# A change to a kernel

A Trainium2 kernel in Tile. Each change is traced through the code before it is run; then its result is given, and at the end why.

## The reference

~~~python
import jax, jax.numpy as jnp
from jax import lax
import numpy as np
D_MODEL = 1024
BATCH = 1
SEQ = 512
DEPTH = 2
N_MIXERS = 2
FOURIER_GROUPS = 4
FOURIER_GROUP_DIM = D_MODEL // FOURIER_GROUPS
RET_HEADS = 4
RET_QK_DIM = D_MODEL // RET_HEADS
RET_V_DIM = 2 * RET_QK_DIM
RET_CHUNK = 128
ROPE_BASE = 10000.0
D_FF = -(-8 * D_MODEL // (3 * 256)) * 256
EPS = 1e-6
kernel_name = "hybrid_fourier_retention_adaln_encoder"
def rmsnorm(x, g):
    xf = x.astype(jnp.float32)
    y = xf * lax.rsqrt(jnp.mean(xf * xf, axis=-1, keepdims=True) + EPS)
    return (y * g.astype(jnp.float32)).astype(x.dtype)
def modulate(h, shift, scale):
    return h * (1.0 + scale[:, None, :]) + shift[:, None, :]
def fourier_mixer(h, w_o):
    B, S, D = h.shape
    hg = h.astype(jnp.float32).reshape(B, S, FOURIER_GROUPS, FOURIER_GROUP_DIM)
    f = jnp.fft.fftn(hg, axes=(1, 3), norm="ortho").real.astype(h.dtype)
    return f.reshape(B, S, D) @ w_o
def rotary(x, pos):
    half = x.shape[-1] // 2
    inv_freq = ROPE_BASE ** (-jnp.arange(half, dtype=jnp.float32) / half)
    ang = pos[:, None] * inv_freq[None, :]
    cos, sin = jnp.cos(ang), jnp.sin(ang)
    x1, x2 = x[..., :half], x[..., half:]
    return jnp.concatenate([x1 * cos - x2 * sin, x1 * sin + x2 * cos], axis=-1)
def chunk_retention(q, k, v, log_gamma, inclusive):
    B, H, S, dk = q.shape
    dv = v.shape[-1]
    C = RET_CHUNK
    N = S // C
    to_chunks = lambda a: jnp.moveaxis(a.reshape(B, H, N, C, a.shape[-1]), 2, 0)
    qc, kc, vc = to_chunks(q), to_chunks(k), to_chunks(v)
    t = jnp.arange(C)
    diff = t[:, None] - t[None, :]
    mask = (diff >= 0) if inclusive else (diff > 0)
    lg = log_gamma.astype(jnp.float32)[:, None, None]
    dmask = jnp.where(mask, jnp.exp(jnp.where(mask, diff, 0).astype(jnp.float32) * lg), 0.0)
    tf = t.astype(jnp.float32)[None, :, None]
    q_decay = jnp.exp((tf + 1.0) * lg)
    k_decay = jnp.exp((C - 1.0 - tf) * lg)
    chunk_decay = jnp.exp(C * lg)
    def step(R, xs):
        qb, kb, vb = xs
        scores = jnp.einsum('bhtd,bhsd->bhts', qb, kb) * dmask
        inner = jnp.einsum('bhts,bhsv->bhtv', scores, vb)
        cross = jnp.einsum('bhtd,bhdv->bhtv', qb, R) * q_decay
        R = R * chunk_decay + jnp.einsum('bhsd,bhsv->bhdv', kb * k_decay, vb)
        return R, inner + cross
    R0 = jnp.zeros((B, H, dk, dv), jnp.float32)
    _, out = lax.scan(step, R0, (qc, kc, vc))
    return jnp.moveaxis(out, 0, 2).reshape(B, H, S, dv)
def retention_mixer(h, w_in, w_out, log_g_fwd, log_g_bwd):
    B, S, _ = h.shape
    H, dk, dv = RET_HEADS, RET_QK_DIM, RET_V_DIM
    proj = h @ w_in
    q, k, v, g = jnp.split(proj, [H * dk, 2 * H * dk, 2 * H * dk + H * dv], axis=-1)
    heads = lambda a, d: a.astype(jnp.float32).reshape(B, S, H, d).transpose(0, 2, 1, 3)
    pos = jnp.arange(S, dtype=jnp.float32)
    q = rotary(heads(q, dk), pos)
    k = rotary(heads(k, dk), pos) * (dk ** -0.5)
    v = heads(v, dv)
    y_fwd = chunk_retention(q, k, v, log_g_fwd, True)
    flip = lambda a: jnp.flip(a, axis=2)
    y_bwd = flip(chunk_retention(flip(q), flip(k), flip(v), log_g_bwd, False))
    y = y_fwd + y_bwd
    mu = jnp.mean(y, axis=-1, keepdims=True)
    var = jnp.mean(jnp.square(y - mu), axis=-1, keepdims=True)
    y = (y - mu) * lax.rsqrt(var + EPS)
    y = y.transpose(0, 2, 1, 3).reshape(B, S, H * dv).astype(h.dtype)
    return (jax.nn.silu(g) * y) @ w_out
def swiglu(h, w_in, w_out):
    gate, up = jnp.split(h @ w_in, 2, axis=-1)
    return (jax.nn.silu(gate) * up) @ w_out
def setup_inputs(seed: int = 0) -> dict:
    key = jax.random.key(seed)
    ks = jax.random.split(key, 14)
    D, F = D_MODEL, D_FF
    n_four = len(range(0, DEPTH, N_MIXERS))
    n_ret = len(range(1, DEPTH, N_MIXERS))
    ret_in_w = 2 * RET_HEADS * RET_QK_DIM + 2 * RET_HEADS * RET_V_DIM
    ret_v_w = RET_HEADS * RET_V_DIM
    nrm = lambda k, shape, s: jax.random.normal(k, shape, jnp.float32) * s
    return {
        "x": nrm(ks[0], (BATCH, SEQ, D), 1.0),
        "c": nrm(ks[1], (BATCH, D), 1.0),
        "w_ada": nrm(ks[2], (DEPTH, D, 6 * D), 0.5 * D ** -0.5),
        "b_ada": nrm(ks[3], (DEPTH, 6 * D), 0.01),
        "norm_mix_g": 1.0 + nrm(ks[4], (DEPTH, D), 0.02),
        "norm_ffn_g": 1.0 + nrm(ks[5], (DEPTH, D), 0.02),
        "w_fourier_out": nrm(ks[6], (n_four, D, D), D ** -0.5),
        "w_ret_in": nrm(ks[7], (n_ret, D, ret_in_w), D ** -0.5),
        "w_ret_out": nrm(ks[8], (n_ret, ret_v_w, D), ret_v_w ** -0.5),
        "w_ffn_in": nrm(ks[9], (DEPTH, D, 2 * F), D ** -0.5),
        "w_ffn_out": nrm(ks[10], (DEPTH, F, D), F ** -0.5),
        "final_norm_g": 1.0 + nrm(ks[11], (D,), 0.02),
        "w_ada_final": nrm(ks[12], (D, 2 * D), 0.5 * D ** -0.5),
        "b_ada_final": nrm(ks[13], (2 * D,), 0.01),
    }
def reference(x, c, w_ada, b_ada, norm_mix_g, norm_ffn_g, w_fourier_out, w_ret_in, w_ret_out,
              w_ffn_in, w_ffn_out, final_norm_g, w_ada_final, b_ada_final):
    hidx = jnp.arange(RET_HEADS, dtype=jnp.float32)
    log_g_fwd = jnp.log1p(-jnp.exp2(-5.0 - hidx))
    log_g_bwd = jnp.flip(log_g_fwd)
    c_act = jax.nn.silu(c)
    for i in range(DEPTH):
        mod = c_act @ w_ada[i] + b_ada[i]
        sh1, sc1, g1, sh2, sc2, g2 = jnp.split(mod, 6, axis=-1)
        h = modulate(rmsnorm(x, norm_mix_g[i]), sh1, sc1)
        j = i // N_MIXERS
        if i % N_MIXERS == 0:
            m = fourier_mixer(h, w_fourier_out[j])
        else:
            m = retention_mixer(h, w_ret_in[j], w_ret_out[j], log_g_fwd, log_g_bwd)
        x = x + g1[:, None, :] * m
        h = modulate(rmsnorm(x, norm_ffn_g[i]), sh2, sc2)
        x = x + g2[:, None, :] * swiglu(h, w_ffn_in[i], w_ffn_out[i])
    shf, scf = jnp.split(c_act @ w_ada_final + b_ada_final, 2, axis=-1)
    return modulate(rmsnorm(x, final_norm_g), shf, scf)
_drawn_inputs = setup_inputs
def setup_inputs(seed=0):
    import zlib
    import numpy as np
    out = dict(_drawn_inputs(seed))
    spreads = {}
    factors = {'b_ada': 3.445,
     'norm_mix_g': 6.683,
     'norm_ffn_g': 6.915,
     'final_norm_g': 2.977,
     'b_ada_final': 4.284}
    for name, (base, spread) in spreads.items():
        noise = np.random.default_rng([zlib.crc32(name.encode()), seed]).standard_normal(out[name].shape)
        drawn = base * np.exp(spread * noise) if base else spread * noise
        out[name] = __import__('jax').numpy.asarray(drawn.astype(out[name].dtype))
    for name, factor in factors.items():
        out[name] = (out[name] * factor).astype(out[name].dtype)
    return out
~~~

## The kernel

This version passes the check below. Parts that the changes do not touch are left out, as marked.

~~~python
import math
import numpy as np
import concourse.bass as bass
import concourse.tile as tile
from concourse import mybir
from concourse._compat import with_exitstack
from concourse.masks import make_identity
F32 = mybir.dt.float32
F32R = mybir.dt.float32r
I32 = mybir.dt.int32
AF = mybir.ActivationFunctionType
ALU = mybir.AluOpType
P = 128
D = 1024
S = 512
DEPTH = 2
H = 4
DK = 256
DV = 512
FF = 2816
EPS = 1e-6
NT = S // P
ND = D // P
UNITS = FF // 256
SCALES = [(0, 1), (0, 4), (1, 1), (1, 4), (2, 1)]
VECTORS = SCALES + [(i, ch) for i in range(DEPTH) for ch in (0, 2, 3, 5)] + [(2, 0)]
FFN_SUPER = [(0, 3), (3, 2), (5, 2), (7, 2), (9, 2)]
FFN_AFTER = {3: [0], 5: [1], 7: [2], 10: [3, 4]}
MASK_W = 896
LOOK = 4
LOADS = 4
SUMS = 2
URGENT = 500
def _plan():
    plan = {}
    def put(name, w, layer, k0, nk, c0, nc):
        plan[name] = (w, layer, k0, nk, c0, nc)
# ... lines 38 to 47 left out
        for ch in range(6):
            for q in range(ND):
                put(("ada", i, ch, q), "w_ada", i, None, None, 1024 * ch + P * q, P)
    for ch in range(2):
# ... lines 52 to 63 left out
def _packed(inputs):
# ... lines 65 to 69 left out
    for name, (w, layer, k0, nk, c0, nc) in _plan().items():
        src = inputs[w] if layer is None else inputs[w][layer]
        if k0 is None:
            b = src[:, c0 : c0 + nc].T
        else:
            b = src[k0 * P : (k0 + nk) * P, c0 : c0 + nc].reshape(nk, P, nc).transpose(1, 0, 2)
        lst = parts.setdefault(w, [])
        where[name] = (w, len(lst))
        lst.append(b.reshape(P, D))
    return {w: np.stack(v) for w, v in parts.items()}, where
def _tables():
    t = np.arange(S // 2)
    ang = 2 * np.pi * ((t[:, None] * np.arange(S // 2 + 1)[None, :]) % S) / S
    cos = np.cos(ang)
    cos[0, 1::2] = 0
    seq = np.concatenate([cos, np.zeros((S // 2, 1)), np.sin(ang)[:, : S // 2]], axis=1)
    g = D // 4
    d = np.arange(g)
    ang = 2 * np.pi * ((d[:, None] * d[None, :]) % g) / g
    scale = 1.0 / math.sqrt(S * g)
    cos = np.cos(ang) * scale
    ch = np.concatenate([cos[:, :P], cos[:, P : P + 1], cos[:, 1:P], np.sin(ang[:, :P]) * scale], axis=1)
    half = DK // 2
    f32 = np.float32
    inv = f32(10000.0) ** (-np.arange(half, dtype=f32) / f32(half))
    a = (np.arange(S, dtype=f32)[None, :] * inv.astype(f32)[:, None]).astype(np.float64)
    rot = np.concatenate([np.cos(a), np.sin(a)], axis=1)
    lgf = np.log1p(-np.exp2(-5.0 - np.arange(H)))
    lgb = lgf[::-1]
    diff = np.arange(MASK_W)[None, :] - (S - P) - np.arange(P)[:, None]
    mask = [
        np.where(diff >= 0, np.exp(np.maximum(diff, 0) * lgf[h]), np.exp(np.maximum(-diff, 0) * lgb[h])) * DK**-0.5
        for h in range(H)
    ]
    def rows(x):
        return x.reshape(-1, P, x.shape[1]).transpose(1, 0, 2).reshape(P, -1)
    return {
        "t_seq": rows(seq).astype(f32),
        "t_ch": rows(ch).astype(f32),
        "t_rot": rot.astype(f32),
        "t_mask": np.concatenate(mask, axis=1).astype(f32),
    }
class InOrder:
    def __init__(self, tc, *engines):
        self.tc, self.before = tc, dict.fromkeys(engines)
    def __enter__(self):
        self.known = len(self.tc.nc.cur_bb.bb.instructions)
    def __exit__(self, *_):
        order = mybir.DependencyInfo(mybir.DependencyClass.NoSync, mybir.DependencyReason.DATA)
        for i in self.tc.nc.cur_bb.bb.instructions[self.known :]:
            if i.engine in self.before:
                last = self.before[i.engine]
                if last is not None:
                    self.tc.add_manual_dep(i, last, order, reason="in order")
                self.before[i.engine] = i.name
@with_exitstack
def trunk(ctx, tc, A, where, out):
    nc = tc.nc
    pool = lambda name, bufs, **kw: ctx.enter_context(tc.tile_pool(name=name, bufs=bufs, **kw))
# ... lines 129 to 139 left out
    RS = -8192.0
    def ps():
        return psum.tile([P, 512], F32, name="ps")
    def t2k():
        return tmp.tile([P, 512], F32, name="t2k")
    def t4k(dtype=F32):
        return big.tile([P, D], dtype, name="t4k")
    def held(tag, dtype=F32R):
        return hpool.tile([P, D], dtype, name=tag)
    def tok(m):
        return slice(m * P, (m + 1) * P)
    def half(n):
        return slice(n * 512, (n + 1) * 512)
    def f32(ap):
        return ap.bitcast(F32)
    def k2(t):
        return t.rearrange("p (k c) -> p k c", k=2)
    def k4(t):
        return t.rearrange("p (k c) -> p k c", k=4)
    def split(dst_h, dst_l, src, low=None):
        nc.scalar.copy(out=dst_h, in_=src)
        (low or nc.vector).tensor_tensor(out=dst_l, in0=src, in1=f32(dst_h), op=ALU.subtract)
    def mm3(o, a, b, first, last, **kw):
        (ah, al), (bh, bl) = a, b
        nc.tensor.matmul(o, ah, bh, start=first, stop=False, **kw)
        nc.tensor.matmul(o, ah, bl, start=False, stop=False, **kw)
        nc.tensor.matmul(o, al, bh, start=False, stop=last, **kw)
    def rsqrt_steps(columns, ys):
        ys += [small.tile([P, 1], F32, name=f"rs_y{n}") for n in range(len(columns))]
        us = [small.tile([P, 1], F32, name=f"rs_u{n}") for n in range(len(columns))]
        every = list(zip(columns, ys, us))
        for m, y, u in every:
# ... lines 172 to 174 left out
            )
        yield
        s = 1.0
        for _ in range(3):
            for m, y, u in every:
                nc.vector.scalar_tensor_tensor(out=u, in0=y, scalar=m, in1=y, op0=ALU.mult, op1=ALU.mult)
            yield
            for m, y, u in every:
                nc.vector.scalar_tensor_tensor(
                    out=y, in0=u, scalar=-3.0 * s * s, in1=y, op0=ALU.add, op1=ALU.mult
                )
            yield
            s = -2.0 * s**3
        assert s == RS
    def rsqrt_of(columns):
        ys = []
        for _ in rsqrt_steps(columns, ys):
            pass
        return ys
    def guarded(v, scale):
        m = small.tile([P, 1], F32, name="rs_m")
        nc.vector.tensor_scalar(out=m, in0=v, scalar1=scale, scalar2=EPS, op0=ALU.mult, op1=ALU.add)
        return m
    c_act = const.tile([P, D], F32, name="c_act")
    vectors = const.tile([P, 20 * ND], F32, name="vectors")
    c_cols, gains, bias = vectors[:, 0:ND], vectors[:, ND : 6 * ND], vectors[:, 6 * ND :]
    scratch = pool("scratch", 1, space=bass.MemoryType.DRAM)
    def spot(n, dtype=F32):
        return xpool.tile([P, D], dtype, name=f"x{n}")
    x = [spot(n) for n in range(4)]
    def xt(j):
        return x[j // 2][:, half(j % 2)]
    ident = const.tile([P, P], F32, name="ident")
    warm = small.tile([P, 1], F32, name="warm")
# ... lines 209 to 211 left out
    one = const.tile([1, S // 2], F32R, name="one")
    program = []
    def add(fn, *needs):
        program.append((needs, fn))
    steps, at, fresh = [], {}, []
    state = {"step": 0, "load": 0, "piece": 0}
    loads, ready, mods, low_on, opening, wide = {}, {}, {}, {}, set(), set()
    closing, shares = [], {(0, 1): 2, (0, 0): 2, (0, 3): 4, (0, 4): 4}
    def pieces_of(step):
        if step[0] == "ada" or len(step) != 5:
            return [step]
        kind, i, u, tag, _ = step
        if (kind, i, u) in opening:
            ks = {"1": [(0, 0)], "2": [(1, 0)], "7": [(0, 1), (1, 1)]}
        else:
            ks = {"1": [(0, 0)], "2": [(1, 0), (0, 1)], "6": [(1, 1)]}
        return [(kind, i, u, k, s) for k, s in ks.get(tag, [])]
    def issue(upto):
        while state["load"] < min(upto, len(fresh)):
            name = fresh[state["load"]]
            w, n = where[name]
            if name[:3] in wide and name[4] == 1:
                t = t4k()
            elif name[:3] == ("ada", 0, 1) and name[3] >= 4:
                t = highs.tile([P, D], F32, name="high")
            elif name[:3] == ("ada", 0, 0) and name[3] < 4:
                t = lows.tile([P, D], F32, name="low")
            else:
                t = raws.tile([P, D], F32, name="raw")
            nc.sync.dma_start(out=t, in_=A[w][n])
            loads[name] = t
            state["load"] += 1
    def high_low(raw, on=None):
        h = highs.tile([P, D], F32R, name="high")
        low = lows.tile([P, D], F32R, name="low")
        split(h, low, raw, on)
        return h, low
    def use_next():
        step = steps[state["step"]]
        state["step"] += 1
        state["piece"] += len(pieces_of(step))
        issue(state["piece"] + LOADS)
        if step[0] == "ada":
            conditioning(step, loads.pop(step))
        elif len(step) == 5:
            ready[step] = combined(step)
        else:
            h, low = (k2(t) for t in high_low(loads.pop(step), low_on.get(step)))
            ready[step] = [(h[:, k, :], low[:, k, :]) for k in range(2)]
    def combined(step):
        kind, i, u, tag, _ = step
        r = lambda k, s: loads[kind, i, u, k, s]
        def minus(dst, p, q, eng=nc.gpsimd):
            eng.tensor_tensor(out=dst, in0=p, in1=q, op=ALU.subtract)
        if tag == "1":
            o = high_low(r(0, 0), low_on.get(step))
        elif tag == "2":
            o = high_low(r(1, 0), low_on.get(step))
            if (kind, i, u) not in opening:
                minus(r(0, 0), r(0, 1), r(0, 0))
        elif tag == "7":
            if (kind, i, u) in opening:
                minus(r(0, 0), r(0, 1), r(0, 0))
                minus(r(0, 1), r(1, 1), r(0, 1))
            o = high_low(loads.pop((kind, i, u, 0, 1)))
        elif tag == "6":
            t2 = comb.tile([P, D], F32, name="t2")
            minus(t2, r(1, 1), r(0, 0))
            minus(r(1, 0), r(1, 0), t2)
            o = high_low(t2, low_on.get(step))
            if (kind, i, u) not in opening:
                minus(r(0, 1), r(1, 1), r(0, 1))
        else:
            o = high_low(loads.pop((kind, i, u, *{"5": (0, 0), "3": (1, 1), "4": (1, 0)}[tag])))
        return k4(o[0]), k4(o[1])
    def settle(key, q=ND - 1):
        last = at["ada", *key, q]
        while state["step"] <= last:
            use_next()
        closed()
    def run():
        for needs, fn in program:
            if needs:
                upto = max(at[n] for n in needs) + 1 + LOOK
                while state["step"] < min(upto, len(steps)):
                    use_next()
            fn(*[ready.pop(n) for n in needs])
    def conditioning(step, t):
        _, i, ch, q = step
        n = i * 6 + ch
        if q == 0:
            mods[i, ch] = const.tile([P, ND], F32, name=f"mod{n}")
        v = mods[i, ch]
        nc.vector.scalar_tensor_tensor(
            out=t, in0=t, scalar=1.0, in1=c_act, op0=ALU.mult, op1=ALU.mult, accum_out=v[:, q : q + 1]
        )
        closed()
        size = shares.get((i, ch), ND)
        if (q + 1) % size == 0:
            closing.append((i, ch, q + 1 - size, q))
    def closed():
        if not closing:
            return
        i, ch, first, q = closing.pop()
        v = mods[i, ch][:, first : q + 1]
        cols = lambda n: slice(n * ND + first, n * ND + q + 1)
        nc.vector.tensor_tensor(out=v, in0=v, in1=bias[:, cols(VECTORS.index((i, ch)))], op=ALU.add)
        if (i, ch) in SCALES:
            nc.vector.tensor_tensor(out=v, in0=v, in1=gains[:, cols(SCALES.index((i, ch)))], op=ALU.mult)
    def part(t):
        return slice(t * 256, (t + 1) * 256)
    class Norm:
        def __init__(self, i, sc, sh):
            self.key = (i, sc), (i, sh)
            self.turned, self.mean, self.r = {}, {}, {}
            self.start()
        def sums(self, t, j):
            for c in range(2):
                if j in (0, 4, 7):
                    self.turned[t, c] = ps()
                o = self.turned[t, c]
                nc.tensor.transpose(o[:, tok(j % 4)], xt(j)[:, part(t)][:, tok(c)], ident)
                if j not in (3, 6, 7):
                    continue
                cols = slice(0 if j < 7 else 384, 512 if j != 6 else 384)
                ss = small.tile([P, 1], F32, name=f"ss{c}{j}")
                with tc.high_priority(offset=URGENT):
                    nc.scalar.activation(out=o[:, cols], in_=o[:, cols], func=AF.Square, accum_out=ss)
                    if j == 3:
                        nc.vector.tensor_scalar(out=ss, in0=ss, scalar1=1.0 / D, scalar2=EPS, op0=ALU.mult, op1=ALU.add)
                    else:
                        nc.vector.scalar_tensor_tensor(
                            out=ss, in0=ss, scalar=1.0 / D, in1=self.mean[t, c], op0=ALU.mult, op1=ALU.add
                        )
                self.mean[t, c] = ss
        def rate(self, t):
            o = ps()
            self.r[t] = o[:, 0:256]
            with tc.high_priority(offset=URGENT):
                for c, r in enumerate(rsqrt_of([self.mean[t, c] for c in range(2)])):
                    nc.tensor.transpose(o[:, tok(c)], r.broadcast_to([P, P]), ident)
        def spread(self, t, k):
            for key in self.key:
                settle(key, 4 * k + 3)
            with tc.high_priority(offset=URGENT):
                self.half(t, k)
        def scale(self, t):
            self.rate(t)
            for k in range(2):
                self.spread(t, k)
        def modulated(self, t, j, dst):
            sc, sh = (mods[k][:, j : j + 1] for k in self.key)
            nc.vector.scalar_tensor_tensor(
                out=dst, in0=xt(j)[:, part(t)], scalar=sc, in1=self.r[t], op0=ALU.mult, op1=ALU.mult
            )
            nc.scalar.activation(out=dst, in_=dst, func=AF.Identity, bias=sh)
    class Quarters(Norm):
        TAGS = {"1": 0, "2": 1, "6": 2, "3": 3, "7": 4, "5": 5, "4": 6}
        def start(self):
            self.h, self.l, self.q = {}, {}, {}
        def half(self, t, k):
# ... lines 373 to 375 left out
            def parts(tag, src):
                n = self.TAGS[tag]
                h, low = held(f"a{n}"), held(f"a{n + 7}")
                split(h, low, src)
                self.h[tag], self.l[tag] = k4(h), k4(low)
            def combine(dst, p, q, op):
                nc.vector.tensor_tensor(out=dst, in0=p, in1=q, op=op)
# ... lines 383 to 385 left out
            elif k == 0:
                a11 = self.q[0, 0]
                combine(a11, a11, q, ALU.subtract)
                parts("7", a11)
            else:
                a11, a12, a21 = (self.q.pop(n) for n in ((0, 0), (0, 1), (1, 0)))
                combine(a11, q, a11, ALU.subtract)
                parts("6", a11)
# ... lines 394 to 398 left out
        def op(self, t):
            return self.h[t], self.l[t]
    class Final(Norm):
        def start(self):
            pass
        def half(self, t, k):
            for j in range(4 * k, 4 * k + 4, 2):
                y = t2k()
                for i in range(2):
                    self.modulated(t, j + i, y[:, part(i)])
                nc.sync.dma_start(out=out[j * P : (j + 2) * P, part(t)].rearrange("(k p) t -> p k t", p=P), in_=k2(y))
    def add_gated(key, j, sl, o):
        nc.vector.scalar_tensor_tensor(
            out=xt(j)[:, sl], in0=o, scalar=mods[key][:, j : j + 1], in1=xt(j)[:, sl], op0=ALU.mult, op1=ALU.add
        )
    def out_product(a, names, key, tail, ns=range(2)):
        last = 2 * len(names[0]) - 1
        for n in ns:
            banks = []
            for i, name in enumerate(names[n]):
                def act(w, n=n, i=i, banks=banks):
                    if i == 0:
                        banks += [ps() for _ in range(4)]
                    if 2 * i + 1 == last:
                        settle(key)
                    for j in range(4):
                        for k, b in enumerate(w):
                            kt = 2 * i + k
                            mm3(banks[j], [t[:, tok(j)] for t in b], a(kt), kt == 0, kt == last)
                        if 2 * i + 1 == last:
                            add_gated(key, 4 * n + j, slice(0, S), banks[j])
                add(act, name)
                if tail:
                    tail.pop(0)()
    def out_product_last(a, names, key, following, ns=range(2)):
        w, squared = {}, []
        def act(t, n, *pieces):
            if t == 0:
                w[n] = [b for piece in pieces for b in piece]
                if n == ns[0]:
                    settle(key)
                    made["norm"] = following()
            nxt = made["norm"]
            if ns[0] == n:
                squared.extend((t, j) for j in range(4 * n))
            for c in range(4):
                j = 4 * n + c
                o = ps()[:, 0:256]
                for k, b in enumerate(w[n]):
                    first, last = k == 0, k == len(w[n]) - 1
                    b, m = [p[:, tok(c)] for p in b], [p[:, part(t)] for p in a(k)]
                    mm3(o, b, m, first, last)
                with tc.high_priority(offset=URGENT):
                    add_gated(key, j, part(t), o)
                squared.append((t, j))
                while len(squared) > SUMS:
                    nxt.sums(*squared.pop(0))
                if (t, j) == (1, 3 if ns[0] == 0 else 6):
                    nxt.rate(0)
                    nxt.spread(0, 0)
                    if ns[0] == 0:
                        nxt.spread(0, 1)
        for t in range(2):
            for n in ns:
                add(lambda *p, t=t, n=n: act(t, n, *p), *(names[n] if t == 0 else ()))
    def last_sums():
        for j in range(ND - SUMS, ND):
            made["norm"].sums(1, j)
    made = {}
    def fourier():
        hs = S // 2
        f = []
        def front():
            tab, xin, cs = [], {}, []
            nc.sync.dma_start(out=vectors, in_=A["vectors"])
            for n in range(2):
                o = ps()
                for j in range(4):
                    nc.tensor.transpose(o[:, tok(j)], c_cols[:, 4 * n + j : 4 * n + j + 1].broadcast_to([P, P]), ident)
                cs.append(o)
            for p in range(2):
                for m in (p, p + 2):
# ... lines 481 to 483 left out
                nc.sync.dma_start(out=t, in_=A["t_seq"][:, p * (S + 2) : (p + 1) * (S + 2)])
                tab.append(t)
            issue(12)
            cht = held("a13", F32)
            nc.sync.dma_start(out=cht[:, 0 : 6 * P], in_=A["t_ch"])
            ch = cht[:, 0 : 6 * P].rearrange("p (k c) -> p k c", k=2)
            banks = {}
            def turn(m):
                for k in range(2):
# ... lines 493 to 495 left out
                    for i in range(2):
# ... lines 497 to 499 left out
                        elif m == 2:
                            nc.scalar.copy(out=dst[:, :, hs : hs + 1], in_=src[:, :, 0:1])
                            nc.scalar.copy(out=dst[:, :, S - P + 1 : S], in_=src[:, :, P - 1 : 0 : -1])
                        else:
                            nc.scalar.copy(out=dst[:, :, hs + 1 : hs + 1 + P], in_=src[:, :, ::-1])
            tabs, means, e, o, eh, el, oh, ol = ([] for _ in range(8))
            halves = [half(n) for n in range(2)]
            for p in range(2):
                th, tl = (held(f"a{2 * p + n}")[:, 0 : S + 2] for n in range(2))
                nc.gpsimd.tensor_scalar(out=th, in0=tab[p], scalar1=1.0, scalar2=0.0, op0=ALU.mult, op1=ALU.add)
                nc.gpsimd.tensor_tensor(out=tl, in0=tab[p], in1=f32(th), op=ALU.subtract)
                tabs.append((th, tl))
                for n, v in enumerate((eh, el, oh, ol)):
                    v.append(held(f"a{4 + 4 * p + n}"))
                e.append(t4k())
                o.append(t4k())
            def squares(p):
                means.append([])
                for m, junk in ((p, el[p]), (p + 2, ol[p])):
                    ss = small.tile([P, 1], F32, name=f"ss{m}")
                    nc.scalar.activation(out=junk, in_=xin[m], func=AF.Square, accum_out=ss)
                    means[p].append(ss)
            def fold(p, c):
                nc.vector.scalar_tensor_tensor(
                    out=e[p][:, c], in0=xin[p][:, c], scalar=rs[0], in1=o[p][:, c], op0=ALU.mult, op1=ALU.add
                )
                nc.scalar.copy(out=eh[p][:, c], in_=e[p][:, c])
                yield
                nc.vector.scalar_tensor_tensor(
                    out=o[p][:, c], in0=xin[p][:, c], scalar=rs[0], in1=o[p][:, c], op0=ALU.mult, op1=ALU.subtract
                )
                nc.scalar.copy(out=oh[p][:, c], in_=o[p][:, c])
                yield
            def scaled(p):
                for c in halves:
                    nc.vector.tensor_scalar(
                        out=o[p][:, c], in0=xin[p + 2][:, c], scalar1=rs[1], scalar2=None, op0=ALU.mult
                    )
            def lows_of(p):
                for c in halves:
                    nc.vector.tensor_tensor(out=el[p][:, c], in0=e[p][:, c], in1=f32(eh[p][:, c]), op=ALU.subtract)
                    nc.gpsimd.tensor_tensor(out=ol[p][:, c], in0=o[p][:, c], in1=f32(oh[p][:, c]), op=ALU.subtract)
                    yield
            with InOrder(tc, mybir.EngineType.Activation):
                for n in range(2):
                    nc.scalar.activation(out=one[:, n::2], in_=ident[0:1, :], func=AF.Copy, scale=0.0, bias=float(n))
                nc.vector.tensor_scalar(out=gains, in0=gains, scalar1=1.0 / RS, scalar2=None, op0=ALU.mult)
                scales = bias[:, 0 : len(SCALES) * ND]
                nc.vector.tensor_scalar(out=scales, in0=scales, scalar1=1.0, scalar2=None, op0=ALU.add)
                squares(0)
                for n, c in enumerate(cs):
                    nc.scalar.activation(out=c_act[:, half(n)], in_=c, func=AF.Silu)
                rs = rsqrt_of([guarded(m, 1.0 / D) for m in means[0]])
                squares(1)
                scaled(0)
                for c in halves:
                    for _ in fold(0, c):
                        pass
                more = []
                parts = rsqrt_steps([guarded(m, 1.0 / D) for m in means[1]], more)
                for todo in (range(2), lows_of(0), range(3)):
                    for _ in todo:
                        next(parts, None)
                rs = more
                scaled(1)
                for c in halves:
                    for _ in fold(1, c):
                        pass
                for _ in lows_of(1):
                    pass
            pairs = [
                (((eh[p], el[p]), 0, hs + 2, 0), ((oh[p], ol[p]), hs, hs, hs + 2), tabs[p]) for p in range(2)
            ]
            for p, (even, odd, tabs) in enumerate(pairs):
                for d in range(ND):
                    if p == 0:
                        banks[d] = ps()
                    for t, c, w, at in (even, odd):
                        mm3(
                            banks[d][:, c : c + w], [v[:, tok(d)] for v in t], [v[:, at : at + w] for v in tabs],
                            p == c == 0, p == 1, skip_group_check=True,
                        )
                    if p == 0:
                        for v in odd[0]:
                            nc.tensor.matmul(
                                banks[d][:, 0:hs], v[0:1, tok(d)], one, start=False, stop=False, skip_group_check=True
                            )
            a, sines = [], []
            for g in range(4):
                settle((0, 1), min(2 * g + 2, ND - 1))
                t = k2(held(f"a{g}", F32))
                for k in range(2):
                    d = 2 * g + k
                    nc.scalar.mul(out=t[:, k, :], in_=banks[d], mul=mods[0, 1][:, d : d + 1])
                a.append(t)
                if g % 2 == 0:
                    o = k2(ps())
                for k in range(2):
                    nc.tensor.matmul(o[:, g % 2, :], ch[:, k, 2 * P :], t[:, k, hs:S], start=k == 0, stop=k == 1)
                if g % 2 == 0:
                    continue
                q = k2(t2k())
                nc.scalar.copy(out=q, in_=o)
                nc.gpsimd.memset(q[:, :, 0:1], 0.0)
                sines += [q[:, i, :] for i in range(2)]
                turn(g // 2)
                turn(2 + g // 2)
            made.update(ch=ch, a=a, sines=sines)
        def halves_of(g):
            ch, a, q = made["ch"], made["a"][g], made["sines"][g]
            tiles = []
            for i in range(2):
                o = ps()
                for k in range(2):
                    nc.tensor.matmul(
                        o[:, 0 : hs + 1], ch[:, k, tok(i)], a[:, k, 0 : hs + 1], start=k == 0, stop=k == 1
                    )
                tiles.append((o, t2k(), k2(held(f"a{4 + 2 * g + i}"))))
            yield
            for (o, t, p), signs in zip(tiles, ((ALU.subtract, ALU.add), (ALU.add, ALU.subtract))):
                nc.scalar.copy(out=t[:, hs : hs + 1], in_=o[:, hs : hs + 1])
                nc.vector.tensor_tensor(out=t[:, 0:hs], in0=o[:, 0:hs], in1=q, op=signs[0])
                nc.vector.tensor_tensor(
                    out=t[:, hs + 1 : S], in0=o[:, hs - 1 : 0 : -1], in1=q[:, hs - 1 : 0 : -1], op=signs[1]
                )
                nc.scalar.copy(out=p[:, 0, :], in_=t)
            yield
            for o, t, p in tiles:
                nc.vector.tensor_tensor(out=p[:, 1, :], in0=t, in1=f32(p[:, 0, :]), op=ALU.subtract)
                f.append((p[:, 0, :], p[:, 1, :]))
        going, order = [], InOrder(tc, mybir.EngineType.DVE)
        def stage(g):
            if g < 4:
                settle((0, 0), 2 * g)
            with tc.high_priority(offset=URGENT):
                for it in going[: max(g - 1, 0)]:
                    next(it, None)
            if g < 4:
                settle((0, 0), min(2 * g + 2, ND - 1))
                a = made["a"][g]
                nc.vector.scalar_tensor_tensor(
                    out=a[:, :, 0], in0=mods[0, 0][:, 2 * g : 2 * g + 2], scalar=float(S), in1=a[:, :, 0],
                    op0=ALU.mult, op1=ALU.add,
                )
                going.append(halves_of(g))
                next(going[g])
            with tc.high_priority(offset=URGENT):
                for it in going[max(g - 1, 0) : g]:
                    next(it, None)
        def ordered(fn, *args):
            with order:
                fn(*args)
        add(lambda: ordered(front))
        names = [[("wo", n, g) for g in range(4)] for n in range(2)]
        for n in names:
            for name in n:
                low_on[name] = nc.gpsimd
        stages = [lambda g=g: add(lambda: ordered(stage, g)) for g in range(6)]
        for st in stages[:3]:
            st()
        out_product(lambda k: f[k], names, (0, 2), stages[3:], ns=[0])
        out_product_last(lambda k: f[k], names, (0, 2), lambda: Quarters(0, 4, 3), ns=[1])
    class Unit:
        def __init__(self, kind, i, u, quarter, turned=False, urgent=0):
            self.key, self.quarter, self.turned, self.urgent = (kind, i, u), quarter, turned, urgent
        def p(self, tag):
            add(lambda w: self.product(tag, w), (*self.key, tag, 0))
        def ps(self, tags):
            for tag in tags:
                self.p(tag)
        def product(self, tag, w):
            norm = made["norm"]
            if tag in "127":
                self.__dict__["xwz"["127".index(tag)]] = ps()
            o = {"1": "x", "2": "w", "6": "x", "7": "z", "5": "x", "3": "x", "4": "z"}[tag]
            o = self.__dict__[o]
            for j in range(2):
                for k in range(4):
                    a = [t[:, k, tok(j) if self.turned else slice(0, 256)] for t in norm.op(tag)]
                    b = [t[:, k, slice(0, 256) if self.turned else tok(j)] for t in w]
                    if not self.turned:
                        a, b = b, a
                    mm3(
                        o[:, j * 256 : (j + 1) * 256], a, b, tag in "127" and j == k == 0, k == 3, skip_group_check=True,
                    )
            copies = {"1": "c11", "6": "c21", "5": "c22"}
            plus = {"2": "c11", "5": "c22", "4": "c21"}
            with tc.high_priority(offset=URGENT):
                if tag in copies:
                    t = t2k()
                    nc.scalar.copy(out=t, in_=o)
                    self.__dict__[copies[tag]] = t
                if tag in plus:
                    t = self.__dict__[plus[tag]]
                    nc.vector.tensor_tensor(out=t, in0=t, in1=self.z if tag == "5" else o, op=ALU.add)
            if tag in "2534":
                t, c, done = {"2": (0, 0, "c11"), "5": (1, 1, "c22"), "3": (0, 1, "x"), "4": (1, 0, "c21")}[tag]
                with tc.high_priority(offset=self.urgent):
                    self.quarter(t, c, self.__dict__[done], tag == "3")
    def first_units(u0, u1, u2, channels=False):
        for u in (u0, u1, u2):
            opening.add(u.key)
            for t in ("126" if u is u0 else "1" if u is u1 else "2"):
                low_on[(*u.key, t, 0)] = nc.gpsimd
        wide.add(u1.key)
        spread = lambda t, k: add(lambda: made["norm"].spread(t, k))
        u0.p("1")
        if channels:
            add(last_sums)
            u1.p("1")
            add(lambda: made["norm"].rate(1))
            spread(1, 0)
            u2.p("1")
# ... lines 713 to 716 left out
            u2.p("2")
        else:
            add(last_sums)
            u0.p("2")
            u1.p("1")
            add(lambda: made["norm"].scale(1))
            u1.p("2")
            u2.ps("12")
# ... lines 725 to 727 left out
    def swiglu(hid):
        c = {}
        def quarter(t, s, a, in_psum):
            if s == 0:
                nc.scalar.activation(out=a, in_=a, func=AF.Silu)
            c[t, s] = a
            if not c.keys() >= {(t, 0), (t, 1)}:
                return
            sg, up = c[t, 0], c[t, 1]
# ... lines 737 to 745 left out
    def ffn(i, following):
        hid, tail = [], []
        units = [Unit("fi", i, u, swiglu(hid)) for u in range(UNITS)]
        def drain():
            if tail:
                tail.pop(0)()
        def out_of(s):
            u0, nu = FFN_SUPER[s]
            names = [[("fo", i, u, n) for u in range(u0, u0 + nu)] for n in range(2)]
            a = lambda k: hid[2 * u0 + k]
            if s + 1 < len(FFN_SUPER):
                out_product(a, names, (i, 5), tail)
            else:
                out_product_last(a, names, (i, 5), following)
        first_units(*units[:3], channels=i == 0)
        for n in range(1, UNITS):
# ... lines 762 to 768 left out
            elif n > 2:
# ... lines 770 to 773 left out
                u.ps("675")
            tail.extend([lambda u=u: u.p("3"), lambda u=u: u.p("4")])
            for s in FFN_AFTER.get(n, []):
                out_of(s)
    def retention(i, following):
        r, tail, banks = {}, [], {}
        turns = lambda h, *ms: add(lambda: [turn(m, h) for m in ms])
        def drain():
            if tail:
                tail.pop(0)()
        def keep_x():
            for n in range(4):
                r["x", n] = scratch.tile([P, D], F32, name=f"keep{n}")
                nc.sync.dma_start(out=r["x", n], in_=x[n])
        def load_rot(n):
            r["rot"] = k2(spot(n))
            nc.sync.dma_start(out=r["rot"], in_=A["t_rot"].rearrange("p (k t) -> p k t", t=S))
        def load_mask(h):
            r["mask"] = spot(0)
            nc.sync.dma_start(out=r["mask"][:, 0:MASK_W], in_=A["t_mask"][:, h * MASK_W : (h + 1) * MASK_W])
        def rotary():
            new = {}
            def quarter(t, s, a, in_psum):
                if s not in new:
                    new[s] = r["qk"[s]] = k2(t4k(F32R)), k2(t4k(F32R))
                hi, lo = new[s]
                sl = slice(t * 256, (t + 1) * 256)
                u, v = t2k(), t2k()
                nc.vector.tensor_tensor(out=k2(u), in0=k2(a), in1=r["rot"][:, :, sl], op=ALU.mult)
                nc.vector.tensor_tensor(out=k2(v), in0=k2(a), in1=r["rot"][:, ::-1, sl], op=ALU.mult)
                nc.vector.tensor_tensor(out=u[:, 0:256], in0=u[:, 0:256], in1=u[:, 256:512], op=ALU.subtract)
                nc.vector.tensor_tensor(out=u[:, 256:512], in0=v[:, 0:256], in1=v[:, 256:512], op=ALU.add)
                split(hi[:, :, sl], lo[:, :, sl], k2(u))
            return quarter
        def values_in():
            new = {}
            def quarter(t, s, a, in_psum):
                if t not in new:
                    new[t] = r["v", t] = k2(t4k(F32R)), k2(t4k(F32R))
                vh, vl = new[t]
                sl = slice(s * 256, (s + 1) * 256)
                split(vh[:, :, sl], vl[:, :, sl], k2(a))
            return quarter
        def gated():
            def quarter(t, s, a, in_psum):
                sg = t2k() if in_psum else a
                nc.scalar.activation(out=sg, in_=a, func=AF.Silu)
                if "yn" in r:
                    times(t, s, sg)
                else:
                    r["early"] = t, s, sg
            return quarter
        def times(t, s, sg):
            yn = r["yn"][t][:, :, s * 256 : (s + 1) * 256]
            nc.vector.tensor_tensor(out=yn, in0=yn, in1=k2(sg), op=ALU.mult)
        def scores(st):
            sc = ps()
            (qh, ql), (kh, kl) = r["q"], r["k"]
            for d in range(2):
                mm3(sc, (kh[:, d, tok(st)], kl[:, d, tok(st)]), (qh[:, d, :], ql[:, d, :]), d == 0, d == 1)
            p = k2(spot(1 + st % 2, F32R))
            pf = t2k()
            a = S - P - st * P
            nc.vector.tensor_tensor(out=pf, in0=sc, in1=r["mask"][:, a : a + S], op=ALU.mult)
            split(p[:, 0, :], p[:, 1, :], pf)
            r["p", st] = p
        def values():
            y = [ps() for _ in range(NT)]
            for st in range(NT):
                p = r.pop(("p", st))
                vh, vl = r["v", st // 2]
                for m in range(NT):
                    mm3(
                        y[m], (p[:, 0, tok(m)], p[:, 1, tok(m)]), (vh[:, st % 2, :], vl[:, st % 2, :]), st == 0, st == NT - 1
                    )
                if st + 2 < NT:
                    scores(st + 2)
            r["yn"] = [k2(spot(3 + n)) for n in range(2)]
            for m in range(NT):
                st6 = small.tile([P, 6], F32, name="st6")
                mv = small.tile([P, 2], F32, name="mv")
                sc = small.tile([P, 1], F32, name="gn_scale")
                sh = small.tile([P, 1], F32, name="gn_shift")
                nc.vector.bn_stats(out=st6, in_=y[m])
                nc.vector.bn_aggr(out=mv, in_=st6)
                (rs,) = rsqrt_of([guarded(mv[:, 1:2], 1.0)])
                nc.vector.tensor_scalar(out=sc, in0=rs, scalar1=1.0 / RS, scalar2=None, op0=ALU.mult)
                nc.vector.scalar_tensor_tensor(out=sh, in0=mv[:, 0:1], scalar=-1.0, in1=sc, op0=ALU.mult, op1=ALU.mult)
                nc.scalar.activation(
                    out=r["yn"][m // 2][:, m % 2, :], in_=y[m], func=AF.Identity, scale=sc, bias=sh
                )
            if "early" in r:
                times(*r.pop("early"))
        def turn(m, h):
            o = ps()
            for k in range(4):
                nc.tensor.transpose(o[:, tok(k)], r["yn"][m // 2][:, m % 2, tok(k)], ident)
            if h < H - 1:
                if m == 0:
                    r["z", h] = scratch.tile([P, 4, S], F32, name=f"z{h}")
# ... lines 874 to 882 left out
        def load_z(h, tags):
            parts = [k2(held(t) if tags else t4k(F32R)) for t in tags or range(4)]
            r["zz", h] = [parts[0:2], parts[2:4]]
            for k in range(4):
                t = t2k()
                nc.sync.dma_start(out=t, in_=r["z", h][:, k, :])
                zh, zl = r["zz", h][k // 2]
                split(zh[:, k % 2, :], zl[:, k % 2, :], t)
# ... lines 891 to 906 left out
        def unit(kind, h):
            quarter, turned = {"qk": (rotary, False), "v": (values_in, True), "g": (gated, True)}[kind]
            return Unit(kind, 0, h, quarter(), turned, URGENT if h else 0)
        def later(u):
            tail.extend([lambda: u.p("3"), lambda: u.p("4")])
# ... lines 912 to 965 left out
        def back():
            for n in range(4):
                x[n] = spot(n)
                nc.sync.dma_start(out=x[n], in_=r["x", n])
# ... lines 970 to 973 left out
        out_product_last(lambda k: [t[:, k % 2, :] for t in r["z"][k // 2]], names, (i, 2), following)
    def chunk(i, ch):
        return [("ada", i, ch, q) for q in range(ND)]
    def phase(fn, *args):
        start = len(program)
        fn(*args)
        return [n for needs, _ in program[start:] for n in needs]
    def mix(blocks, extra, skip, every):
        order = list(blocks[:skip])
        for n, b in enumerate(blocks[skip:]):
            if extra and n % every == 0:
                order.append(extra.pop(0))
            order.append(b)
        assert not extra
        return order
# ... lines 989 to 995 left out
    first, second = (chunk(0, 4)[n : n + 4] + chunk(0, 3)[n : n + 4] for n in (0, 4))
# ... lines 997 to 1005 left out
def kernel(**inputs):
# ... lines 1007 to 1021 left out
    for name, a in arrays.items():
        a = np.ascontiguousarray(a)
        feeds[f"in_{name}"] = a
        A[name] = nc.dram_tensor(f"in_{name}", a.shape, mybir.dt.from_np(a.dtype), kind="ExternalInput").ap()
    out = nc.dram_tensor("out_y", (D, S), F32, kind="ExternalOutput").ap()
# ... lines 1027 to 1031 left out
~~~

## The check

Each version is built for the chip and then run in the instruction-level simulator with its race detector on. The run must end, and the outputs must be finite and agree with the reference within bounds. A version can fail by a data race, a semaphore race, a deadlock, NaN or inf, wrong values, a read of memory that it has not written, or a refusal by the build. The simulator fills memory that was never written with NaN and refuses most reads of bytes that still belong to an earlier tile. Tile gives a tile its slot at its first write; tiles of one tag take their slots in the order in which the code first writes them, while other ready work may be reordered; a deadlock over slots is found when the kernel is built.

## Change 1, to the kernel above

~~~diff
--- before.py
+++ after.py
@@ -285,10 +285,15 @@
             o = high_low(loads.pop((kind, i, u, *{"5": (0, 0), "3": (1, 1), "4": (1, 0)}[tag])))
         return k4(o[0]), k4(o[1])
     def settle(key, q=ND - 1):
+        if key not in shares:
+            q = ND - 1
         last = at["ada", *key, q]
         while state["step"] <= last:
             use_next()
-        closed()
+        for name, it in closing:
+            if name[:2] == key and name[2] <= q:
+                for _ in it:
+                    pass
     def run():
         for needs, fn in program:
             if needs:
@@ -305,17 +310,16 @@
         nc.vector.scalar_tensor_tensor(
             out=t, in0=t, scalar=1.0, in1=c_act, op0=ALU.mult, op1=ALU.mult, accum_out=v[:, q : q + 1]
         )
-        closed()
+        for _, it in closing:
+            next(it, None)
         size = shares.get((i, ch), ND)
         if (q + 1) % size == 0:
-            closing.append((i, ch, q + 1 - size, q))
-    def closed():
-        if not closing:
-            return
-        i, ch, first, q = closing.pop()
+            closing.append(((i, ch, q), closed(i, ch, q + 1 - size, q)))
+    def closed(i, ch, first, q):
         v = mods[i, ch][:, first : q + 1]
         cols = lambda n: slice(n * ND + first, n * ND + q + 1)
         nc.vector.tensor_tensor(out=v, in0=v, in1=bias[:, cols(VECTORS.index((i, ch)))], op=ALU.add)
+        yield
         if (i, ch) in SCALES:
             nc.vector.tensor_tensor(out=v, in0=v, in1=gains[:, cols(SCALES.index((i, ch)))], op=ALU.mult)
     def part(t):
@@ -586,7 +590,8 @@
                             )
             a, sines = [], []
             for g in range(4):
-                settle((0, 1), min(2 * g + 2, ND - 1))
+                settle(*((0, 1), 2 * g + 3) if g < 3 else ((0, 0), 1))
+                settle((0, 1), 2 * g + 1)
                 t = k2(held(f"a{g}", F32))
                 for k in range(2):
                     d = 2 * g + k
@@ -628,14 +633,20 @@
                 nc.vector.tensor_tensor(out=p[:, 1, :], in0=t, in1=f32(p[:, 0, :]), op=ALU.subtract)
                 f.append((p[:, 0, :], p[:, 1, :]))
         going, order = [], InOrder(tc, mybir.EngineType.DVE)
-        def stage(g):
+        def lows_of_two(g):
             if g < 4:
                 settle((0, 0), 2 * g)
-            with tc.high_priority(offset=URGENT):
-                for it in going[: max(g - 1, 0)]:
-                    next(it, None)
+            if g >= 2:
+                with tc.high_priority(offset=URGENT):
+                    next(going[g - 2], None)
+        def sums_of_two(g):
+            if g < 3:
+                settle((0, 0), 2 * g + 2)
+            if 0 < g < 5:
+                with tc.high_priority(offset=URGENT):
+                    next(going[g - 1])
             if g < 4:
-                settle((0, 0), min(2 * g + 2, ND - 1))
+                settle((0, 0), 2 * g + 1)
                 a = made["a"][g]
                 nc.vector.scalar_tensor_tensor(
                     out=a[:, :, 0], in0=mods[0, 0][:, 2 * g : 2 * g + 2], scalar=float(S), in1=a[:, :, 0],
@@ -643,9 +654,6 @@
                 )
                 going.append(halves_of(g))
                 next(going[g])
-            with tc.high_priority(offset=URGENT):
-                for it in going[max(g - 1, 0) : g]:
-                    next(it, None)
         def ordered(fn, *args):
             with order:
                 fn(*args)
@@ -654,10 +662,14 @@
         for n in names:
             for name in n:
                 low_on[name] = nc.gpsimd
-        stages = [lambda g=g: add(lambda: ordered(stage, g)) for g in range(6)]
-        for st in stages[:3]:
-            st()
-        out_product(lambda k: f[k], names, (0, 2), stages[3:], ns=[0])
+        for g in range(2):
+            add(lambda g=g: ordered(lows_of_two, g))
+            add(lambda g=g: ordered(sums_of_two, g))
+        add(lambda: ordered(lows_of_two, 2))
+        def between(g):
+            add(lambda: ordered(sums_of_two, g))
+            add(lambda: ordered(lows_of_two, g + 1))
+        out_product(lambda k: f[k], names, (0, 2), [lambda g=g: between(g) for g in range(2, 5)], ns=[0])
         out_product_last(lambda k: f[k], names, (0, 2), lambda: Quarters(0, 4, 3), ns=[1])
     class Unit:
         def __init__(self, kind, i, u, quarter, turned=False, urgent=0):
~~~

### Trace

1. The diff, hunk by hunk.
 - `settle`: `q` becomes ND-1 for keys not in `shares`; entries of `closing` matching key and `q` are run to the end.
 - `conditioning`/`closed`: `closing` now keeps pairs (name, generator). Each conditioning step advances every generator once. `closed` yields between the bias add and the gain multiply on `mods` columns.
 - `front`: settles two columns further ahead, then the pair it uses.
 - `stage` is split into `lows_of_two` and `sums_of_two`; the second phase of g-1 moves before the first phase of g. Tags touched include `ps`, `t2k`, `a0`..`a11`.
 - The program order: five adds, then `between(2..4)` as the tail of `out_product`.

2. `closing` generators. For (0,1) the size is 2. q=0: nothing is closing. q=1: the pair ((0,1,1), closed(0,1,0,1)) is appended after the loop. q=2: `next` emits the add on columns 0..1. q=3: `next` emits the multiply on 0..1, since (0,1) is in SCALES; group 2..3 is appended. A third `next` gives None. Could the bias or gain be applied twice? An exhausted generator emits nothing, so each group gets one add and at most one multiply. For (0,0), not in SCALES, the second advance just ends. The bias and gain slices depend only on the arguments `i, ch, first, q`, bound per call, so no late binding occurs. Running a generator never appends to `closing` and never re-enters `settle`, so iterating the list is sound.

3. Does every read of `mods` still find a closed group? The old `closed()` took any pending entry; the new one takes only its own key.
 - `front`, g=0: settle((0,1),3), then settle((0,1),1); the mul reads columns 0 and 1, closed. g=1 reads 2 and 3 after q=5. g=3: the starred conditional parses as one choice, giving settle((0,0),1), then settle((0,1),7); columns 6 and 7 closed.
 - `sums_of_two(0)` reads columns 0:2 of (0,0) after settle((0,0),1). g=2 reads 4:6 after q=5; g=3 reads 6:8 after q=7.
 - `spread(t,k)` on (0,4) and (0,3), size 4: q=3 then 7, matching group ends 3 and 7.
 - `add_gated` follows `settle(key)` in `out_product` and `out_product_last`, with q=7.
 The retention part in lines 912 to 965 and `out_piece` are not printed, so any reader of `mods` there cannot be checked.

4. Does forcing q to 7 for unshared keys consume steps too early, so that weight tiles fill `high`/`low`? Such a key, say (1,4), is closed only as one group of eight. In the earlier version `spread(t,0)` asked for q=3, yet read columns that only the group ending at 7 completes. Its correct values require all eight to have been consumed by that point. The new bound therefore demands nothing further, and the step stream stays where it was.

5. Look-ahead in `front`. At g=0 the old bound was q=2, now 3; g=1 4 to 5; g=2 6 to 7; g=3 (0,1,7) to (0,0,1). Could the extra loads wait on a slot released later? `use_next` for an ada step calls `conditioning(step, loads.pop(step))`, which releases the tile it was loaded into. The old stage 0 immediately after `front` consumed up to (0,0,2), before any product popped `ready`. The new version reaches the same mark at `sums_of_two(0)`. Within `front`, only the position moves; the sequence transforms it now overlaps read the `held` tiles, `tab` and `xin` (partly in left-out lines), whose printed reads come earlier in program order. Nothing printed there needs those slots afterwards.

6. Later consumption: stages 0 to 2 formerly reached (0,0,6) before the first product. Now `lows_of_two(2)` asks for 4, `sums_of_two(2)` asks for 6 after product 0, and `sums_of_two(3)` asks for 7 after product 1. The demands are the same or later, so the pool load cannot grow from this.

7. The phases of `halves_of`.
 - sums 0: phase 1 of 0.
 - sums 1: phase 2 of 0, phase 1 of 1; lows 2: phase 3 of 0.
 - sums 2: phase 2 of 1, phase 1 of 2; lows 3: phase 3 of 1.
 - sums 3 and lows 4: phase 2 of 2, phase 1 of 3, phase 3 of 2.
 - sums 4: phase 2 of 3; lows 5: phase 3 of 3.
 `next(going[g - 1])` without a default always stops at the second yield, so no StopIteration escapes. The third uses the default None.

8. Is `f` long enough when a product asks for it? Product 0 uses f[0], f[1]: lows 2 precedes it, length 2. `between(2)` then gives length 4 for product 1; `between(3)` 6 for product 2; `between(4)` 8 for product 3. The tail list of three is popped after products 0, 1 and 2; `out_product_last` then sees all eight. Append order is g ascending, so the k indices keep their meaning.

9. Slots. PSUM: phase 1 takes two banks. Going from g-1 to g, the two older banks are now evacuated before the next pair is written, so at most two are live between stages. Product 0 adds four, giving six of the eight banks the Trainium skill's PSUM page lists, with two for the next pair even before release. `t2k`: each phase 2 writes two tiles, read last by phase 3, which comes before the next phase 2; with the two sine tiles this makes four, as in the previous order. `held` a{4+2g+i} is first written in phase 2, after the `pairs` matmuls that read eh/el/oh/ol under those tags; Tile orders the reuse.

10. Ordering. `InOrder` adds DVE edges that follow creation order, and data edges also follow code order. Could the edges close a cycle through a conditioning step created outside `ordered`, with the add inside and the multiply outside? Both write the same `mods` columns, tracked by Tile, and both point backwards in the code. Neither of these two edges points forward. No new operand form is introduced: the same bias, gain and matmul instructions are merely reordered, so engine and memory legality is unchanged.

11. Weighing. No step leaves a column read before closure, an `f` index early, or a slot held by a later instruction. The riskiest new access is the read of `mods[0, 0][:, 2 * g : 2 * g + 2]` in `sums_of_two`, closed by `settle((0, 0), 2 * g + 1)`. The remaining doubt is in unprinted step ordering and pool sizes. The forecast is a pass.

Verdict before the run: it passes the check (chance of passing: 88 in 100).

### Result

The version passed the check.

## Why change 1 passed

A near version gave wrong values:

~~~text
output 0 (1, 512, 1024): relative error 4.060e+02 (under 2e-2 is asked for); farthest at (0, 121, 450): 49583.87890625 for -36.763980865478516
~~~

From that version to this one:

~~~diff
--- before.py
+++ after.py
@@ -286,4 +286,6 @@
         return k4(o[0]), k4(o[1])
     def settle(key, q=ND - 1):
+        if key not in shares:
+            q = ND - 1
         last = at["ada", *key, q]
         while state["step"] <= last:
~~~

The easiest place to break is `spread`, which asks `settle(key, 4 * k + 3)`, so q is 3 for k=0. A key outside `shares`, such as (2, 1), has `size` ND, and its one entry in `closing` ends at q=7. The new `settle` only runs entries with `name[2] <= q`; 7 <= 3 fails. The rule comes from the code. The lines `if key not in shares:` and `q = ND - 1` raise q to 7, so the bias and gain are emitted before `self.half(t, 0)` reads columns 0 to 3. Shared keys (0, 3) and (0, 4) close at 3 and 7 and need no raise. The kernel before the change was protected by `closed()`, which popped whatever was pending, without looking at key or q.

The near version lacks those two lines. An entry left pending stays open until two later conditioning steps have advanced it (the first emits the bias add, the second the multiply) or until `settle(key, 7)` runs it. The gain carries `1.0 / RS`, with RS = -8192, so a missed multiply leaves the -8192 of `rsqrt_steps` in the values. That fits finite but huge numbers. The farthest error, channel 450, is column 3 (first half), and token 121 lies in `part(0)`: exactly the half read at t=0, k=0. Which norm failed is not named; the final one is likely.

On a chip. No chip run of this version is shown, and a pass in the simulator leaves that open.

The trace in hindsight. The forecast was right. Step 4 came nearest to the deciding line: it saw that an unshared key closes only as one group of eight and asked whether the raised q consumes steps too early. It did not ask what the raise prevents, namely that `name[2] <= q` skips the group ending at 7 when `spread` passes 3. Step 3 checked `spread` only for (0, 3) and (0, 4), so the filter was not tested on the other keys. The pass settles the doubt of step 3 about unprinted readers of `mods`, that of step 5 about reads in left-out lines, and those of step 11 about step order and pool sizes, for this build and simulator run. Steps 3, 5 and 11 said that they leaned on left-out lines.

To carry over. When a close-whatever-is-pending call becomes one filtered by key and last index, compare each caller's index with the index under which that key's group is filed, above all for keys whose group size is the default.
